# A change to a kernel

A Trainium2 kernel in raw Bass. Each change is traced through the code before it is run; then its result is given, and at the end why.

## The inputs

From the reference program:

~~~python
D_MODEL = 2048
BATCH = 1
SEQ = 256
DEPTH = 1
N_BRANCH = 4
BRANCH_WIDTH = D_MODEL // 4
LRU_WIDTH = BRANCH_WIDTH
LRU_BLOCKS = 8
LRU_BLOCK_DIM = LRU_WIDTH // LRU_BLOCKS
LRU_CONV = 4
LRU_C = 8.0
POOL_WIDTH = BRANCH_WIDTH
POOL_WINDOWS = (2, 4, 8, 16)
POOL_GROUPS = 4
POOL_GROUP_DIM = POOL_WIDTH // POOL_GROUPS
SCONV_WIDTH = BRANCH_WIDTH
SCONV_K = 3
ATTN_HEADS = 8
HEAD_DIM = BRANCH_WIDTH // ATTN_HEADS
ATTN_WIDTH = ATTN_HEADS * HEAD_DIM
Q_BLOCK = 128
D_FF = 4 * D_MODEL
EPS = 1e-6
IN_SIZES = (LRU_WIDTH, POOL_WIDTH, 3 * SCONV_WIDTH, 3 * ATTN_WIDTH, ATTN_HEADS, N_BRANCH * D_MODEL)
N_IN = sum(IN_SIZES)
HEAD_DIM_2 = 64
A_HEADS = 8
A_WIDTH = A_HEADS * HEAD_DIM_2
DILATED_PAIRS = ((128, 1), (512, 4), (2048, 16))
B_WIDTH = 512
CONV_WIDTH = 31
C_Q_HEADS = 16
C_KV_HEADS = 2
C_WIDTH = C_Q_HEADS * HEAD_DIM_2
C_WINDOW = 128
MIX_WIDTH = A_WIDTH + B_WIDTH + C_WIDTH
IN_WIDTH = sum(IN_WIDTHS)
D_FF_2 = -(-(8 * D_MODEL) // (3 * 256)) * 256
BLOCK = 128
def setup_inputs(seed=0):
    out = dict(first_inputs(seed))
    for name, value in second_inputs(seed + 1).items():
        if name != "x":
            out[name + "_2"] = value
    return out
def setup_inputs(seed=0):
    import zlib
    import numpy as np
    out = dict(_drawn_inputs(seed))
    spreads = {}
    factors = {'lru_br': 8.0,
     'lru_bi': 8.0,
     'q_norm_g': 4.522,
     'k_norm_g': 4.631,
     'norm1_g_2': 8.0,
     'a_q_g_2': 8.0,
     'a_k_g_2': 8.0,
     'conv_b_2': 26.001,
     'conv_ln_g_2': 45.395,
     'conv_ln_b_2': 43.936,
     'c_q_g_2': 8.0,
     'c_k_g_2': 8.0,
     'c_sinks_2': 129.716,
     'norm2_g_2': 6.291}
    for name, (base, spread) in spreads.items():
        noise = np.random.default_rng([zlib.crc32(name.encode()), seed]).standard_normal(out[name].shape)
        drawn = base * np.exp(spread * noise) if base else spread * noise
        out[name] = __import__('jax').numpy.asarray(drawn.astype(out[name].dtype))
    for name, factor in factors.items():
        out[name] = (out[name] * factor).astype(out[name].dtype)
    return out
~~~

## The kernel

This version passes the check below. Parts that the changes do not touch are left out, as marked.

~~~python
from contextlib import ExitStack
import numpy as np
import concourse.bass as bass
from concourse import mybir
F32 = mybir.dt.float32
F32R = mybir.dt.float32r
I32 = mybir.dt.int32
ALU = mybir.AluOpType
ACT = mybir.ActivationFunctionType
AX = mybir.AxisListType
P = 128
T = 256
# ... lines 13 to 15 left out
NW = 512
UK = 4
UN = KT // UK
RAW = 4
SPL = 2
HV = 2
# ... lines 22 to 65 left out
def build(nc, t, out):
    ctx = ExitStack()
    with ctx:
        sem = lambda name: ctx.enter_context(nc.semaphore(name))
# ... lines 70 to 74 left out
        raw = at("raw", 0, [P, RAW, UK, NW])
        whi = at("whi", 32, [P, SPL, UK, NW], F32R)
        wlo = at("wlo", 48, [P, SPL, UK, NW], F32R)
# ... lines 78 to 143 left out
        tp = ctx.enter_context(nc.psum_tensor("tp", [P, 2, NW], F32))
# ... lines 145 to 179 left out
        nsink = smalls2[:, 192:208]
        bn6 = smalls2[:, 208:220].rearrange("p (m c) -> p m c", m=MT)
        bn2 = smalls2[:, 220:224].rearrange("p (m c) -> p m c", m=MT)
        bn_var, bn_root, bn_inv = [smalls2[:, 224 + 2 * k:226 + 2 * k] for k in range(3)]
        landed = [sem(f"landed{s}") for s in range(RAW)]
        hi_split = sem("hi_split")
        lo_split = sem("lo_split")
        units_used = sem("units_used")
        read_act = sem("read_act")
        read_dve = sem("read_dve")
        turned = sem("turned")
        op_hi = sem("op_hi")
        op_lo = sem("op_lo")
        staged = sem("staged")
        x_in = [sem(f"x_in{j}") for j in range(UN)]
        x_back = [sem(f"x_back{j}") for j in range(UN)]
        gain_in = [sem(f"gain_in{n}") for n in range(1, 4)]
        sq_done = sem("sq_done")
        gain_landed, gain_turned, gain_ready = sem("gain_landed"), sem("gain_turned"), sem("gain_ready")
        msq_done, rms_done, rstd_done = sem("msq_done"), sem("rms_done"), sem("rstd_done")
        dve_own, pool_own = sem("dve_own"), sem("pool_own")
        consts, pads = sem("consts"), sem("pads")
        rc_ready = sem("rc_ready")
        rows_in, bc_in, f_in, sw_in = sem("rows_in"), sem("bc_in"), sem("f_in"), sem("sw_in")
        par_turned, par_ready = sem("par_turned"), sem("par_ready")
        stored = sem("stored")
        side_turned = sem("side_turned")
        side_read = sem("side_read")
        f_rows = sem("f_rows")
        u_ready, lru_mm, r_ready, g_ready, a_ready = (
            sem("u_ready"), sem("lru_mm"), sem("r_ready"), sem("g_ready"), sem("a_ready"))
        lam_abs, lam_exp = sem("lam_abs"), sem("lam_exp")
        c_ready, z_ready = sem("c_ready"), sem("z_ready")
        om_ready, root_ready, h_ready = sem("om_ready"), sem("root_ready"), sem("h_ready")
        gu_ready, asq_ready = sem("gu_ready"), sem("asq_ready")
        pooled, pool_mm, sc_ready, sc_gated = sem("pooled"), sem("pool_mm"), sem("sc_ready"), sem("sc_gated")
        y_hi, y_lo = sem("y_hi"), sem("y_lo")
        f_split, f_mm, f_tok, f_abs, f_exp, f_log, f_cum, cum_mm = [
            sem("f_" + n) for n in ("split", "mm", "tok", "abs", "exp", "log", "cum", "cumm")]
        head_sq, head_sum, head_root, head_scaled, aug_done = [
            sem("head_" + n) for n in ("sq", "sum", "root", "scaled", "aug")]
        qk_done, s_ready, max_ready, p_ready, p_scaled, p_turned, pT_ready, pv_done = [
            sem("at_" + n) for n in ("qk", "s", "max", "p", "scaled", "turn", "pT", "pv")]
        tp_full = [sem(f"tp_full{b}") for b in range(2)]
        tp_free = [sem(f"tp_free{b}") for b in range(2)]
        h2_sq, h2_sum, h2_root, h2_scaled = [
            sem("h2_" + n) for n in ("sq", "sum", "root", "scaled")]
        glu_ready, conv_dve = sem("glu_ready"), sem("conv_dve")
        tap_made = sem("tap_made")
        tap_added = sem("tap_added")
        ln_var, ln_root, ln_done = sem("ln_var"), sem("ln_root"), sem("ln_done")
        mix_hi, conf_hi, conf_lo = sem("mix_hi"), sem("conf_hi"), sem("conf_lo")
        masks_raw, mults_ready, masks_ready = sem("masks_raw"), sem("mults_ready"), sem("masks_ready")
        sink_arg, sink_exp = sem("sink_arg"), sem("sink_exp")
        pads2, silu_done = sem("pads2"), sem("silu_done")
        k_zero = sem("k_zero")
        merged_ready = sem("merged_ready")
        class Chain:
            def __init__(self, eng, s):
                self.eng, self.s, self.n = eng, s, 0
            def mark(self, ins):
                ins.then_inc(self.s, 1)
                self.n += 1
                return self.n
            def need(self, n):
                self.eng.wait_ge(self.s, n)
            def done(self, ins):
                self.need(self.mark(ins))
        block = ctx.enter_context(nc.Block())
        def rows_of(w):
            return w.rearrange("(k p) n -> p k n", p=P)
        w_in = rows_of(t["w_in"][0])
        w_br = rows_of(t["w_branch"][0].rearrange("b w n -> (b w) n"))
        w_out = rows_of(t["w_out"][0])
        w_up = rows_of(t["w_mlp_up"][0])
        w_dn = rows_of(t["w_mlp_down"][0])
        w_in2, w_out2, w_gate2, w_up2, w_dn2 = [
            rows_of(t[n][0]) for n in ("w_in_2", "w_out_2", "w_gate_2", "w_up_2", "w_down_2")]
        def load_unit(eng, group, j, w, kt, col, cols=NW):
            if not (isinstance(group, int) and group == 0):
# ... lines 260 to 286 stand in the diff
                        eng.matmul(acc[:, pair, m, 0:cols], hi[:, kt + i, m * P:(m + 1) * P], whi[:, s, i, 0:cols],
# ... lines 288 to 293 stand in the diff
                        mm = eng.matmul(acc[:, pair, m, 0:cols], hi[:, kt + i, m * P:(m + 1) * P], wlo[:, s, i, 0:cols],
                                        start=False, stop=last and i == UK - 1)
            mm.then_inc(units_used, 1)
        def pair_free(eng, run, i=0, runs_a=0, runs_d=0):
            if run < 2:
                return
            who = READERS[run - 2]
            count = readers_before(run - 1, who)
            step = runs_a if who == "A" else runs_d
            eng.wait_ge(read_act if who == "A" else read_dve, count * MT + (i * (step * MT) if step else 0))
        def turn(eng, src, before):
            for m in range(MT):
                if not (isinstance(before, int) and before == 0):
                    eng.wait_ge(op_lo, before + m - 1)
                for c in range(CT):
                    tr = eng.transpose(tp[:, m, c * P:(c + 1) * P], src(m, c), ident[:, :])
                tr.then_inc(turned, 1)
        def turned_hi(eng, before, hi, kt):
            for m in range(MT):
                eng.wait_ge(turned, turns(before) + m + 1)
                eng.activation(hi[:, kt:kt + CT, m * P:(m + 1) * P],
                               tp[:, m].rearrange("p (c t) -> p c t", c=CT), ACT.Copy).then_inc(op_hi, 1)
        def turned_lo(eng, before, hi, lo, kt):
            for m in range(MT):
                eng.wait_ge(op_hi, before + m + 1)
                eng.tensor_tensor(lo[:, kt:kt + CT, m * P:(m + 1) * P],
                                  tp[:, m].rearrange("p (c t) -> p c t", c=CT),
                                  hi[:, kt:kt + CT, m * P:(m + 1) * P].bitcast(F32),
                                  ALU.subtract).then_inc(op_lo, 1)
        G_GATE0, G_LOOP, G_OUT, G_UP0, G_DLOOP, G_DLAST = 8, 13, 28, 32, 36, 60
        R_GATE0, R_LOOP, R_OUT, R_UP0, R_DLOOP, R_DLAST = 8, 16, 40, 44, 48, 72
        T_XN, T_YD, T_MERGED, T_XN2, T_HID, T_XN3 = 0, 8, 10, 18, 26, 58
        def turns(before):
            return before if before <= T_YD else before - MT
        G_HEAD2, G_OUT2, G_PAIR0, G_LOOP2 = 64, 72, 76, 85
        R_HEAD2, R_OUT2, R_PAIR0, R_DOWN0, R_LOOP2 = 76, 84, 96, 102, 106
        T_XN4, T_HID2 = 66, 74
        LOOP2_RUNS, LOOP2_UNITS = 12, 12 * UN
        OUT2 = ([(K_WIN0, n, True, True) for n in range(UN)]
                + [(k, n + m, k == K_CONV, k == K_WIN1) for n in (0, 2) for k in (K_CONV, K_WIN1) for m in range(2)]
                + [(K_DIL, n, True, True) for n in range(UN)])
        def out2_run(u):
            return R_OUT2 + (u if u < UN else UN + OUT2[u][1] if u < 3 * UN else u - UN)
        TAPS_DVE = [0, 2, 4, 6, 6, 6, 6, 6, 6, 7, 7, 8, 8, 8, 8, 8, 8, 8]
        TAPS_ACT = [8, 9, 10, 11, 12, 13, 13, 13, 14, 15, 17, 19, 21, 23, 24, 26, 28, CONV_TAPS]
        Y_STEP = 9 + len(TAPS_DVE)
        CONF_STEP = Y_STEP + 8
        TP0 = ["h0"] + [f"o{a}{m}" for a in (1, 2, 3) for m in range(MT)]
        TP1 = ["h1", "q10", "q11", "k1", "q20", "q21", "y0", "y1", "q30", "q31", "n0", "k30", "n1", "k31"]
        def tp_use(name):
            b = int(name in TP1)
            return b, (TP0, TP1)[b].index(name)
        A0 = [35, 20, 26, 33]
        OUT_STEP = [12, 12, 12, 11]
        class Attention:
            def __init__(self, set_, q, k, v, out, bufs, stats, masks, sinks=None):
                self.set, self.q, self.k, self.v, self.out = set_, q, k, v, out
                self.scores, self.probs, self.probsT = bufs
                self.negmax, self.rowsum, self.rinv = stats
                self.mask, self.sinks = masks, sinks
                self.first = set_ * len(GROUPS)
                self.cols = set_ * MT * HEADS
        attentions = [Attention(
            0, lambda h: qT[0:AUG, h, :], lambda h: kT[0:AUG, h, :], lambda h, kt: v_sb[:, kt, h * HD:(h + 1) * HD],
            lambda tile: tp[:, tile], (scores, probs, probsT), (negmax, rowsum, rinv), mask)]
        def windowed(a):
            return Attention(
                a, lambda h: q2T[:, a - 1, h // 2, :], lambda h: kw[:, a - 1, h % 2, :],
                lambda h, kt: kv_tok[:, kt, P + (a - 1) * HD:P + a * HD], lambda tile: tp[:, 0],
                (scores2, probs2[:3], probsT2), [x[:, a - 1] for x in (negmax2, rowsum2, rinv2)], win_mask,
                (nsink[:, (a - 1) * HEADS:a * HEADS], sink_e[:, a - 1]))
        attentions += [windowed(1), windowed(2), Attention(
            3, lambda h: q2T[:, 0, h // 2, :], lambda h: kd[:, h // 2, h % 2, :],
            lambda h, kt: vd_sb[:, kt, h * HD:(h + 1) * HD], lambda tile: tp[:, 0],
            (scores2, probs2[:2] + probs2[3:], probsT2), [x[:, 2] for x in (negmax2, rowsum2, rinv2)], dil_mask)]
        NORMS2 = [(HEAD2.index(I2_CQ0), q_tok[:, 0], R_CQG, W), (HEAD2.index(I2_CKV), kv_tok[:, :, 0:P], R_CKG, P),
                  (HEAD2.index(I2_CQ1), q_tok[:, 1], R_CQG, W), (HEAD2.index(I2_AQ), q_tok[:, 0], R_AQG, W),
                  (HEAD2.index(I2_AK), k_tok[:, :, :], R_AKG, W)]
        TURNS2 = {15: ("q10", 0, q_tok[:, 0], 0), 16: ("q11", 0, q_tok[:, 0], 1),
                  24: ("q20", 2, q_tok[:, 1], 0), 25: ("q21", 2, q_tok[:, 1], 1),
# ... lines 374 to 383 left out
        def chunk(n, width=NW):
            return slice(n * width, (n + 1) * width) if isinstance(n, int) else bass.ds(n * width, width)
        @block.sync
        def _(sp):
# ... lines 388 to 411 left out
            for j in range(UN):
                sp.dma_start(xres[:, :, chunk(j)],
                             t["x"][0].rearrange("(m p) d -> p m d", p=P)[:, :, chunk(j)]).then_inc(x_in[j], 16)
                load_unit(sp, 0, j, w_in, UK * j, HEAD1[0])
            rows_load()
            for r, col in enumerate(HEAD1[1:]):
                for j in range(UN):
                    load_unit(sp, r + 1, j, w_in, UK * j, col)
                    if r == 0 and j < 3:
                        (forget_load, broadcast_load, group_weights_load)[j]()
            for k in range(NB):
                for j in range(UN):
                    load_unit(sp, G_GATE0 + k, j, w_in, UK * j, IN_GATE + k * D)
            for k in range(NB):
                load_unit(sp, G_GATE0 + NB, k, w_br, CT * k, 0)
            for i in range(3):
                for k in range(NB):
                    for j in range(UN):
                        load_unit(sp, G_LOOP + k + i * 5, j, w_in, UK * j, i * NW + (IN_GATE + k * D + NW))
                for k in range(NB):
                    load_unit(sp, G_LOOP + NB + i * 5, k, w_br, CT * k, i * NW + NW)
            for n in range(UN):
                for j in range(UN):
                    load_unit(sp, G_OUT + n, j, w_out, UK * j, n * NW)
            for c in range(UN):
                for j in range(UN):
                    load_unit(sp, G_UP0 + c, j, w_up, UK * j, c * NW)
            def down_loads(g, q):
                for n in range(UN):
                    for j in range(UN):
                        load_unit(sp, g + n, j, w_dn[:, q * KT:(q + 1) * KT] if isinstance(q, int) else
                                  w_dn[:, bass.ds(q * KT, KT)], UK * j, n * NW)
            for i in range(3):
                down_loads(G_DLOOP + i * 8, i)
                for c in range(UN):
                    for j in range(UN):
                        load_unit(sp, G_DLOOP + UN + c + i * 8, j, w_up, UK * j, i * D + (D + c * NW))
            down_loads(G_DLAST, 3)
            for r, col in enumerate(HEAD2):
                for j in range(UN):
                    load_unit(sp, G_HEAD2 + r, j, w_in2, UK * j, col, head2_cols(col))
            for u, (kt, n, _, _) in enumerate(OUT2):
                load_unit(sp, G_OUT2 + u // UN, u % UN, w_out2, kt, n * NW)
            def pair_loads(g, col):
                for w in (w_gate2, w_up2):
                    for j in range(UN):
                        load_unit(sp, g, j, w, UK * j, col)
# ... lines 459 to 461 left out
            for n in range(UN):
                for k in range(CH2_FIRST):
                    u = n * CH2_FIRST + k
                    load_unit(sp, G_PAIR0 + 2 * CH2_FIRST + u // UN, u % UN, w_dn2, UK * k, n * NW)
            for i in range(2):
                for c in range(CH2_LOOP):
                    pair_loads(i * LOOP2_RUNS + (G_LOOP2 + 2 * c), i * (CH2_LOOP * NW) + (CH2_FIRST + c) * NW)
                for n in range(UN):
                    for j in range(UN):
                        rows = w_dn2[:, bass.ds(i * (CH2_LOOP * CT) + CH2_FIRST * CT, CH2_LOOP * CT)]
                        load_unit(sp, i * LOOP2_RUNS + (G_LOOP2 + 2 * CH2_LOOP + n), j, rows, UK * j, n * NW)
# ... lines 473 to 478 left out
        def _(pool):
# ... lines 480 to 504 left out
            for g in range(CT):
# ... lines 506 to 513 left out
                pool.tensor_tensor(xpT[:, g, PP:], dst[:, PP:], xpT[:, g, PP:], ALU.subtract).then_inc(pooled, 1)
# ... lines 515 to 593 left out
        def _(act):
            def evac(run, out, func=ACT.Copy, done=None, cols=NW):
                act.wait_ge(units_used, UN * (run + 1) if done is None else done)
                for m in range(MT):
                    act.activation(out(m), acc[:, run % 2, m, 0:cols], func, scale=rstd[:, m:m + 1]).then_inc(read_act, 1)
            def relu_evac(run, done):
                evac(run, lambda m: stage[:, m, :], ACT.Relu, done)
            def side_copy(n, out):
                act.wait_ge(side_turned, n + 1)
                rows = out.shape[0]
                act.activation(out, tp[0:rows, n % 2].rearrange("p (c t) -> p c t", c=CT), ACT.Copy).then_inc(side_read, 1)
# ... lines 605 to 635 left out
            def copy_probsT(a, g):
# ... lines 637 to 639 left out
                act.activation(a.probsT[g % 2][:, :], sd[:, 1, :], ACT.Copy).then_inc(pT_ready, 1)
            def mixed_hi(a, tile, hi, kt, done):
                act.wait_ge(pv_done, pairs_before(a, tile))
                act.activation(hi[:, kt:kt + CT, tile * P:(tile + 1) * P],
                               a.out(tile).rearrange("p (c t) -> p c t", c=CT), ACT.Copy).then_inc(done, 1)
# ... lines 645 to 656 left out
            def first_hi(j):
                for b in range(2):
                    act.wait_ge(turned, T_XN + j * MT + b + 1)
                    for c in range(2):
                        k = j * CT + 2 * b + c
                        ins = act.activation(opA_hi[:, k, :], tp[:, b, c * T:(c + 1) * T], ACT.Copy,
# ... lines 663 to 666 left out
            act.activation(gain_col[:, :], sd[:, 0, 0:KT], ACT.Copy).then_inc(gain_ready, 1)
# ... lines 668 to 673 left out
            def side(s):
                if s == 3:
                    act.wait_ge(f_in, 16)
                    act.activation(f_hi[:, :, :], f_raw[:, :, :], ACT.Copy).then_inc(f_split, 1)
                if s == 4:
# ... lines 679 to 681 left out
                    act.activation(par[:, :, :], sd[:, 0, 0:CT * NPAR].rearrange("p (c r) -> p c r", c=CT),
                                   ACT.Copy).then_inc(par_ready, 1)
                if s == 5:
                    act.wait_ge(f_mm, 1)
                    act.activation(f_heads[0:HEADS, :], sd[0:HEADS, 1, 0:T], ACT.Copy).then_inc(f_rows, 1)
                if s == 6:
                    act.wait_ge(f_mm, 2)
                    for m in range(MT):
                        act.activation(ftok[:, m * HEADS:(m + 1) * HEADS], sd[:, 1, T + m * HEADS:T + (m + 1) * HEADS],
                                       ACT.Copy, scale=rstd[:, m:m + 1]).then_inc(f_tok, 1)
# ... lines 692 to 726 left out
                if s == 25:
                    act.wait_ge(h_ready, CT)
                    act.activation(opB_hi[:, 0:CT, :], lru_u[:, :, :], ACT.Copy).then_inc(y_hi, 1)
                if s == 26:
                    head_root_of(0)
                    act.wait_ge(pool_mm, 1)
                    for c in range(CT):
                        act.activation(opB_hi[:, CT + c, :], sd[:, c // 2, (c % 2) * T:(c % 2 + 1) * T], ACT.Copy,
# ... lines 735 to 740 left out
                if s == 31:
                    act.wait_ge(sc_gated, 1)
                    act.activation(opB_hi[:, 2 * CT:3 * CT, :], lru_z[:, :, :], ACT.Copy).then_inc(y_hi, 1)
                if s == 32:
                    evac(7, lambda m: v_sb[:, m, :])
                if s in (33, 34):
# ... lines 747 to 749 left out
                    for half in range(2):
                        side_copy(8 + 2 * m + half, qT[0:AUG, half * CT:(half + 1) * CT, m * P:(m + 1) * P])
                if s in (35, 36):
                    m = s - 35
                    for half in range(2):
                        side_copy(12 + 2 * m + half, kT[0:AUG, half * CT:(half + 1) * CT, m * P:(m + 1) * P])
# ... lines 756 to 837 left out
            def evac2(r, out, func=ACT.Copy):
                evac(R_HEAD2 + r, out, func, (G_HEAD2 + r + 1) * UN, head2_cols(HEAD2[r]))
            def tp_copy(name, out, scale=1.0):
                b, n = tp_use(name)
                act.wait_ge(tp_full[b], n + 1)
                act.activation(out, tp[:, b].rearrange("p (c t) -> p c t", c=CT), ACT.Copy,
# ... lines 844 to 847 left out
            def keys_copy(name, out, norm):
# ... lines 849 to 851 left out
                for e in range(2):
                    rows = slice(e * HD, (e + 1) * HD)
# ... lines 854 to 856 left out
                    ins = act.activation(dst, src, ACT.Copy, scale=head_gain(norm)[rows])
# ... lines 858 to 867 left out
            def side2(s):
# ... lines 869 to 901 left out
                if s == CONF_STEP:
                    act.activation(opA_hi[:, K_CONV:K_CONV + CT, :], silT[:, :, :], ACT.Copy).then_inc(conf_hi, 1)
# ... lines 904 to 913 left out
                if 10 <= s < 9 + len(TAPS_ACT):
                    for k in range(TAPS_ACT[s - 10], TAPS_ACT[s - 9]):
# ... lines 916 to 922 left out
                        for c in range(CT):
                            act.activation(tap_ring[:, e % 2, c, :], hT[:, c, k:k + T], ACT.Copy,
# ... lines 925 to 927 left out
                if s % UN == 0 and 0 < s <= 8 * UN:
# ... lines 929 to 933 left out
                    evac2(r, EVAC2[r], ACT.Sigmoid if r == 1 else ACT.Copy)
# ... lines 935 to 977 left out
        def _(pe):
            def products(group, run, j, hi, lo, kt, mid=None):
                if j == 0:
                    pair_free(pe, run)
                unit_products(pe, group, j, run % 2, hi, lo, kt, j == 0, j == UN - 1, mid=mid)
# ... lines 983 to 997 left out
            def aug_turn(n, aug, m):
                for half in range(2):
                    side_turn(n + half, [aug[:, m * HEADS + half * CT + c, :] for c in range(CT)])
# ... lines 1001 to 1120 left out
            def mid(s):
                if s == 0:
                    xn_turn(1)
                attention_mid(attentions[0], s)
# ... lines 1125 to 1131 left out
            for r in range(12):
                for j in range(UN):
# ... lines 1134 to 1137 left out
                    products(r, r, j, opA_hi, opA_lo, UK * j, lambda: mid(r * UN + j))
# ... lines 1139 to 1149 left out
            def gate_turn(i, last=False):
                for k in range(NB):
                    for j in range(UN):
                        if j == 0:
                            pair_free(pe, R_LOOP + k, i, NB, NB)
                        unit_products(pe, G_LOOP + k + i * 5, j, k % 2, opA_hi, opA_lo, UK * j, j == 0, j == UN - 1)
# ... lines 1156 to 1163 left out
            for n in range(UN):
                for j in range(UN):
                    if n == 0:
                        xn_ready(j, T_MERGED)
                    products(G_OUT + n, R_OUT + n, j, opA_hi, opA_lo, UK * j)
# ... lines 1169 to 1172 left out
            for c in range(UN):
                for j in range(UN):
                    if c == 0:
                        xn_ready(j, T_XN2)
                    products(G_UP0 + c, R_UP0 + c, j, opB_hi, opB_lo, UK * j)
# ... lines 1178 to 1182 left out
            for i in range(3):
                for r in range(2 * UN):
                    down = r < UN
                    for j in range(UN):
# ... lines 1187 to 1190 left out
                        unit_products(pe, i * (2 * UN) + G_DLOOP + r, j, r % 2, opA_hi if down else opB_hi,
                                      opA_lo if down else opB_lo, UK * j, j == 0, j == UN - 1)
# ... lines 1193 to 1197 left out
            for n in range(UN):
                for j in range(UN):
                    if n == 0:
                        xn_ready(j, T_HID + 12 * MT)
                    products(G_DLAST + n, R_DLAST + n, j, opA_hi, opA_lo, UK * j)
# ... lines 1203 to 1262 left out
            for r, col in enumerate(HEAD2):
                for j in range(UN):
# ... lines 1265 to 1268 left out
                    unit_products(pe, G_HEAD2 + r, j, r % 2, opB_hi, opB_lo, UK * j, j == 0, j == UN - 1, head2_cols(col),
                                  lambda: mid2(r * UN + j))
                    side2(r * UN + j)
            for u, (kt, n, first, last) in enumerate(OUT2):
# ... lines 1273 to 1279 left out
                unit_products(pe, G_OUT2 + u // UN, u % UN, run % 2, opA_hi, opA_lo, kt, first, last,
                              mid=lambda: mid2(8 * UN + u))
# ... lines 1282 to 1285 left out
            for r in range(2 * CH2_FIRST):
                for j in range(UN):
                    if r == 0:
                        xn_ready(j, T_XN4)
                    products(G_PAIR0 + r, R_PAIR0 + r, j, opB_hi, opB_lo, UK * j)
# ... lines 1291 to 1294 left out
            for n in range(UN):
                for k in range(CH2_FIRST):
# ... lines 1297 to 1301 left out
                    unit_products(pe, G_PAIR0 + 2 * CH2_FIRST + u // UN, u % UN, n % 2, opA_hi, opA_lo, UK * k,
# ... lines 1303 to 1305 left out
            for i in range(2):
                for r in range(LOOP2_RUNS):
# ... lines 1308 to 1310 left out
                    for j in range(UN):
# ... lines 1312 to 1315 left out
                        unit_products(pe, i * LOOP2_RUNS + (G_LOOP2 + r), j, r % 2, opB_hi if pairs else opA_hi,
                                      opB_lo if pairs else opA_lo, UK * j, j == 0, j == UN - 1)
# ... lines 1318 to 1320 left out
        def _(dve):
            own = Chain(dve, dve_own)
            def first_lo(j):
                for b in range(2):
                    dve.wait_ge(op_hi, T_XN + j * MT + b + 1)
                    for c in range(2):
                        k = j * CT + 2 * b + c
                        ins = dve.scalar_tensor_tensor(opA_lo[:, k, :], tp[:, b, c * T:(c + 1) * T], gain_col[:, k:k + 1],
                                                       opA_hi[:, k, :].bitcast(F32), ALU.mult, ALU.subtract)
# ... lines 1330 to 1382 left out
            def score_step(a, g):
# ... lines 1384 to 1386 left out
                if a.first + g:
                    dve.wait_ge(p_ready, a.cols + c)
# ... lines 1389 to 1401 left out
                dve.tensor_tensor(a.sinks[1][:, c:c + n], a.negmax[:, c:c + n], floor, ALU.subtract).then_inc(sink_arg, 1)
            def scale_probs(a, g):
                tile, heads = GROUPS[g]
                width, n, c = (tile + 1) * P, len(heads), first_column(g)
                cols = slice(c, c + n)
                dve.wait_ge(p_ready, a.cols + c + n)
                if a.sinks:
                    dve.wait_ge(sink_exp, a.first - len(GROUPS) + g + 1)
                    own.done(dve.tensor_tensor(a.rowsum[:, cols], a.rowsum[:, cols], a.sinks[1][:, cols], ALU.add))
                own.done(dve.reciprocal(a.rinv[:, cols], a.rowsum[:, cols]))
                p = a.probs[g % 3][:, :].rearrange("p (h k) -> p h k", k=width)
                dve.tensor_tensor(p, p, a.rinv[:, cols].unsqueeze(2).to_broadcast([P, n, width]),
                                  ALU.mult).then_inc(p_scaled, 1)
            def mixed_lo(a, tile, hi, lo, kt):
                k, tokens = slice(kt, kt + CT), slice(tile * P, (tile + 1) * P)
# ... lines 1417 to 1420 left out
                dve.tensor_tensor(lo[:, k, tokens], a.out(tile).rearrange("p (c t) -> p c t", c=CT),
                                  hi[:, k, tokens].bitcast(F32), ALU.subtract).then_inc(
# ... lines 1423 to 1436 left out
            def side(s):
                if s == 3:
                    dve.wait_ge(f_split, 1)
                    dve.tensor_tensor(f_lo[:, :, :], f_raw[:, :, :], f_hi[:, :, :].bitcast(F32), ALU.subtract).then_inc(f_split, 1)
# ... lines 1441 to 1516 left out
                if s == 26:
                    taps(lru_z, zT, R_SC, 2, 3, SC_TAPS, sc_ready)
                    dve.wait_ge(y_hi, 1)
                    dve.tensor_tensor(opB_lo[:, 0:CT, :], lru_u[:, :, :], opB_hi[:, 0:CT, :].bitcast(F32),
                                      ALU.subtract).then_inc(y_lo, 1)
                if s == 27:
                    head_scale(0, q_aug, B_QG)
                if s == 28:
                    dve.wait_ge(y_hi, 1 + CT)
                    for c in range(CT):
                        dve.scalar_tensor_tensor(opB_lo[:, CT + c, :], sd[:, c // 2, (c % 2) * T:(c % 2 + 1) * T],
                                                 par[:, c, R_PSCALE:R_PSCALE + 1],
                                                 opB_hi[:, CT + c, :].bitcast(F32), ALU.mult, ALU.subtract).then_inc(y_lo, 1)
# ... lines 1530 to 1533 left out
                if s == 32:
                    dve.wait_ge(y_hi, 2 + CT)
                    dve.tensor_tensor(opB_lo[:, 2 * CT:3 * CT, :], lru_z[:, :, :], opB_hi[:, 2 * CT:3 * CT, :].bitcast(F32),
                                      ALU.subtract).then_inc(y_lo, 1)
# ... lines 1538 to 1660 left out
            def side2(s):
# ... lines 1662 to 1719 left out
                if s == Y_STEP + 4:
                    dve.wait_ge(ln_root, 1)
                    own.done(dve.reciprocal(bn_inv[:, :], bn_root[:, :]))
                    for m in range(MT):
                        dve.tensor_scalar(y_tok[:, m, :], y_tok[:, m, :], bn2[:, m, 0:1], bn_inv[:, m:m + 1],
                                          ALU.subtract, ALU.mult).then_inc(ln_done, 1)
                if s == CONF_STEP:
                    dve.wait_ge(conf_hi, 1)
                    dve.tensor_tensor(opA_lo[:, K_CONV:K_CONV + CT, :], silT[:, :, :],
                                      opA_hi[:, K_CONV:K_CONV + CT, :].bitcast(F32), ALU.subtract).then_inc(conf_lo, 1)
# ... lines 1730 to 1797 left out
~~~

## The check

Each version is built for the chip and then run in the instruction-level simulator with its race detector on. The run must end, and the outputs must be finite and agree with the reference within bounds. A version can fail by a data race, a semaphore race, a deadlock, NaN or inf, wrong values, a read of memory that it has not written, or a refusal by the build. The simulator fills memory that was never written with NaN and refuses most reads of bytes that still belong to an earlier tile. The race detector takes semaphore waits and drains, with what follows from them, as order. Queue order serves between TensorE's matmuls and transposes, except in the row-tile case below; on another engine it does not order a compute instruction's write after an earlier compute instruction's read, whatever the distance. It also counts as data races, when nothing orders them, two engines on one PSUM bank and 32-partition quadrant, reads included; two matmuls from different row tiles of one tiling mode into one bank and quadrant; and two Pool instructions in which different Q7 cores both read or both write the same 16 partitions, the cores being counted from each operand's start partition. A wait on an engine's compute instruction covers its earlier compute instructions. Most reads of SBUF or PSUM bytes last written under another tensor's name are refused, padding included.

## Change 1, to the kernel above

~~~diff
--- before.py
+++ after.py
@@ -260,27 +260,29 @@
                 eng.wait_ge(lo_split, group * (UN * HV) + (j - RAW + 1) * HV)
             src = w[:, kt:kt + UK, col:col + cols] if isinstance(col, int) else w[:, kt:kt + UK, bass.ds(col, cols)]
             eng.dma_start(raw[:, j, :, 0:cols], src).then_inc(landed[j], 16)
-        halves = [slice(h * (UK // HV), (h + 1) * (UK // HV)) for h in range(HV)]
+        def parts(group):
+            n = UK // HV if group == 0 else UK
+            return [slice(k, k + n) for k in range(0, UK, n)]
+        def share(k):
+            return (k.stop - k.start) * HV // UK
         def hi_unit(eng, group, j, cols=NW):
             eng.wait_ge(landed[j], group * 16 + 16)
             if not (isinstance(group, int) and group == 0 and j < SPL):
                 eng.wait_ge(units_used, group * UN + j - SPL + 1)
-            for half in range(HV):
-                k = halves[half]
-                eng.activation(whi[:, j % SPL, k, 0:cols], raw[:, j, k, 0:cols], ACT.Copy).then_inc(hi_split, 1)
+            for k in parts(group):
+                eng.activation(whi[:, j % SPL, k, 0:cols], raw[:, j, k, 0:cols], ACT.Copy).then_inc(hi_split, share(k))
         def lo_unit(eng, group, j, cols=NW):
-            for half in range(HV):
-                k = halves[half]
-                eng.wait_ge(hi_split, group * (UN * HV) + j * HV + half + 1)
+            for k in parts(group):
+                eng.wait_ge(hi_split, group * (UN * HV) + j * HV + k.stop * HV // UK)
                 eng.tensor_tensor(wlo[:, j % SPL, k, 0:cols], raw[:, j, k, 0:cols],
-                                  whi[:, j % SPL, k, 0:cols].bitcast(F32), ALU.subtract).then_inc(lo_split, 1)
+                                  whi[:, j % SPL, k, 0:cols].bitcast(F32), ALU.subtract).then_inc(lo_split, share(k))
         def unit_products(eng, group, j, pair, hi, lo, kt, first, last, cols=NW, mid=None):
             s = j % SPL
-            for half in range(HV):
-                if mid and half:
+            for k in parts(group):
+                if mid and k.start:
                     mid()
-                done = group * (UN * HV) + j * HV + half + 1
-                tiles = range(half * (UK // HV), (half + 1) * (UK // HV))
+                done = group * (UN * HV) + j * HV + k.stop * HV // UK
+                tiles = range(k.start, k.stop)
                 eng.wait_ge(hi_split, done)
                 for i in tiles:
                     for m in range(MT):
@@ -288,6 +290,8 @@
                                    start=first and i == 0, stop=False)
                         eng.matmul(acc[:, pair, m, 0:cols], lo[:, kt + i, m * P:(m + 1) * P], whi[:, s, i, 0:cols],
                                    start=False, stop=False)
+                if mid and k == slice(0, UK):
+                    mid()
                 eng.wait_ge(lo_split, done)
                 for i in tiles:
                     for m in range(MT):
~~~

### Trace

1. The diff, in order.
   - `halves` goes. `parts(group)` gives slices (0,2) and (2,4) for group 0 and the single slice (0,4) for any other group. `share(k)` gives the increment for a slice.
   - `hi_unit` alters ACT's writes to `whi`, its reads of `raw`, and its increments of `hi_split`.
   - `lo_unit` alters DVE's reads of `raw` and `whi`, its writes to `wlo`, its wait on `hi_split`, and its increments of `lo_split`.
   - `unit_products` alters the PE loop over slices, the tiles per slice, the value `done`, and the place of `mid()`.
   - The last hunk calls `mid()` after the `whi` matmuls and before the `lo_split` wait, when the slice is the whole unit.

2. Constants: UK = 4, HV = 2, SPL = 2, RAW = 4. The loads take units j = 0..3 for a group, which fits UN = KT // UK = 4 with D = 2048. So `UN * HV` = 8.

3. Is `group == 0` a Python truth? The printed callers pass `r`, `G_GATE0 + k`, `G_LOOP + k + i * 5`, `i * LOOP2_RUNS + (G_LOOP2 + r)`, with `i` and `r` from `range`. All are ints, so `parts` decides the same way on ACT, DVE and PE for one group. Calls of `hi_unit` and `lo_unit` stand in left-out lines; their `group` argument is not visible.

4. Semaphore totals. Group 0, j = 0: slice (0,2) has share 2*2//4 = 1, slice (2,4) has 1. Waits: 0 + 0 + 2*2//4 = 1, then 4*2//4 = 2. They match the increments. At j = 3 the second wait is 6 + 2 = 8, the total after four units.
   Group 1, j = 0: one instruction, share 4*2//4 = 2, total 10; the wait is 8 + 0 + 2 = 10. Group 13, j = 2: before it 13*8 + 4 = 108, after it 110; the wait is 104 + 4 + 2 = 110. For the final unit of any group g, the total becomes 8g + 8 and `done` is 8g + 6 + 2. Every unit still adds 2, so absolute counts elsewhere keep their meaning. `hi_split` is raised only by ACT and `lo_split` only by DVE in the printed lines, so no second source can meet a wait.

5. Is an increment of 2 legal on a compute instruction? `then_inc(hi_split, share(k))` gives 2 outside group 0, and the other compute increments printed are all 1. The Trainium skill's front page lists compute semaphores as incrementing by 1, set against 16 for DMA. That list does not state that an engine update carrying another immediate is refused, and `then_inc` takes a count as its argument. No printed line rejects it. This remains a residual risk of a build refusal, not a found fault.

6. Slot reuse of `raw`. The kept wait is `eng.wait_ge(lo_split, group * (UN * HV) + (j - RAW + 1) * HV)`. Group 1, j = 0: 8 - 6 = 2, which is unit 0 fully subtracted. Group 2, j = 1: 16 - 4 = 12, which is unit 5 (group 1, j = 1) finished, since units 0..5 give 12. Unit 5 raises its count in one step at its completion. ACT's read of that `raw` slot precedes it through the `hi_split` wait in `lo_unit`. Ordered.

7. Slot reuse of `whi`. Group 1, j = 0 waits `units_used` at 4 - 2 + 1 = 3, so units 0..2 are used; slot 0 was last unit 2. `mm.then_inc(units_used, 1)` stands after the loop, so it rides on the last `wlo` matmul of the last slice, which follows every `whi` matmul in PE order. The Trainium skill's TensorE page says matmuls complete in program order. DVE's read of `whi` for unit 2 is covered because PE waited `lo_split` for it before that matmul.
   For `wlo`, DVE's write for unit 4 follows its `hi_split` wait of 10, and ACT raised that after `units_used` reached 3. PE's reads of `wlo` slot 0 in unit 2 are therefore past.

8. Operand shapes. `whi[:, s, (0,4), 0:cols]` is 4 tiles by up to 512, at most 2048 elements per partition, F32R out of F32 in SBUF. It doubles a dimension of an operand that already had it. The ScalarE page allows 64K free elements. The DVE operand is the same SBUF shape, and `bitcast(F32)` keeps 4-byte elements. `cols` below 512 only shortens the inner run. No new memory is allocated.

9. Accumulation. `start=first and i == 0` now sees i = 0..3 in one pass, so exactly one start per (pair, m) bank as before. `stop=last and i == UK - 1` falls at i = 3 in the `wlo` pass. The `lo`-times-`whi` and `hi`-times-`wlo` products cover i = 0..3 once each; only the order of sums changes, within fp32 rounding. A `mid()` between the passes leaves the `acc` bits alone if it writes other banks: `tp` is a separate PSUM tensor, and the earlier placement also sat inside an open `acc` group.

10. How often is `mid` called? Group 0: slice (0,2) has start 0 and is not `slice(0, UK)`; slice (2,4) has start 2, so one call, in the old place. `mid(0)`, which does `xn_turn(1)`, is therefore unmoved. Other groups: start 0 gives no early call, `k == slice(0, 4)` is true, so one call. No step is lost or doubled.

11. Can the moved `mid` deadlock? Formerly `mid(s)` ran once the first halves of hi and lo for unit s were done. Now it needs all of hi for unit s and no lo of unit s. The full hi instruction needs only the landing and `units_used` for units up to s - 2, which PE has passed. In the old code ACT issued both halves back to back in one `hi_unit`, so no ACT side work stood between them. DVE's `lo_unit(s)` waits only `hi_split`. PE demands less of DVE ahead of `mid`, and the following `lo_split` wait is on work not behind `mid` unless DVE already was before. No cycle arises.

12. Does the moved `mid` lose an order? The old first-half `lo_split` wait covered all DVE work issued before `lo_unit(s)`. Now, at `mid(s)`, PE holds only the lo wait of unit s - 1. A write by `mid` to PSUM that DVE read just before `lo_unit(s)` needs its own wait. Conversely, ACT coverage grows.
    Printed pieces: `tp_copy` waits on `tp_full`, with `tp_free` per bank beside it, and attention has `s_ready`, `max_ready`, `p_scaled`, `pT_ready`, `pv_done`. `scale_probs` raises `p_scaled`, and `copy_probsT` raises `pT_ready`. The waits inside `attention_mid` and `mid2` are left out, so whether each names its semaphore is not shown. For the `sd` bank, the pool read by DVE at side 28 lies well before the A0 value of 35, so lo waits of intermediate units cover it if A0[0] marks the first attention step. No printed access loses its only order.

13. Other users of `halves`: none in the printed lines; the left-out ones cannot be checked. `share` and `parts` are read at call time and nothing printed rebinds them.

14. Weighing. Counts, slots, accumulation and the call count of `mid` all close. What stays open is the increment by 2 and an unseen `mid` that leaned on the first-half `lo_split` wait; a data race there would be the likeliest failure. The riskiest new access is `mid`'s PSUM write ahead of the unit's lo wait; only the handshake family above stands in the printed lines, and the closing wait itself is unseen. For the split itself, `eng.wait_ge(lo_split, done)` with `done` = 8g + 2j + 2 closes the reads of `wlo`. The forecast is that this version passes.

Verdict before the run: it passes the check (chance of passing: 77 in 100).

### Result

The version passed the check. It also gave the right result on a Trainium2 chip.

## Why change 1 passed

A near version failed with a data race:

~~~text
PsumBankConflict: PSUM bank conflict (core 0): Activation READ(tp) and the earlier PE WRITE(tp) both use PSUM bank 4, partitions 0-31, and nothing orders them: the earlier instruction is PE instruction #59 and engine Activation is only synchronized with PE instructions through #39.
Prior Instruction I-3653 :  PE Matmult out=[dt.float32@tp_set+384:[[1024, 128], [1, 128]]] in=[dt.float32@ident_60_set:[[128, 128], [1, 128]], dt.float32@xres_56_set+2688:[[4096, 128], [1, 128]]] start_tensor_calc=True stop_tensor_calc=True is_transpose=True tile_size=(128, 128) tile_position=(0, 0)  update:S[turned]++1
[cut]
~~~

From that version to this one:

~~~diff
--- before.py
+++ after.py
@@ -280,4 +280,6 @@
             s = j % SPL
             for k in parts(group):
+                if mid and k.start:
+                    mid()
                 done = group * (UN * HV) + j * HV + k.stop * HV // UK
                 tiles = range(k.start, k.stop)
@@ -289,5 +291,5 @@
                         eng.matmul(acc[:, pair, m, 0:cols], lo[:, kt + i, m * P:(m + 1) * P], whi[:, s, i, 0:cols],
                                    start=False, stop=False)
-                if mid:
+                if mid and k == slice(0, UK):
                     mid()
                 eng.wait_ge(lo_split, done)
~~~

The change could most easily break in group 0, the only group that `parts(group)` still cuts in two. There `unit_products` passes its loop twice per unit, but `mid` must run once. `if mid and k.start:` fires only for the slice (2,4), and `if mid and k == slice(0, UK):` only for a whole unit, so each unit gets one call.

The near version has a bare `if mid:` between the two matmul passes, so group 0 calls `mid` twice per unit. `mid(0)` does `xn_turn(1)`, which is thus issued twice, the first time earlier than before. The message fits this. Offset 2688 in `xres`, with a row of 2048 per token tile, is token tile 1, column 640, which is k = 5 of j = 1. `tp`+384 is b = 0.

Likely, by the printed loops (`xn_turn` itself is left out), #39 ends the first call's b = 0. Four transposes of b = 1, four `wlo` matmuls, eight `whi` matmuls and four repeated transposes then give #59. ACT's wait on `turned` was met by the first copy, so nothing orders its `tp` read with the second. The check and the PSUM page both forbid two engines on one bank and quadrant unordered.

The trace in hindsight. The forecast was right. Step 10 decided it: group 0 gets one call "in the old place", other groups one call, so "No step is lost or doubled". That is just what the near version broke. Steps 4, 6 and 7 recount correctly: 10 for group 1's first unit, 110 for group 13 at j = 2, 12 and 3 for the slot waits. 

Step 12 rested on left-out waits in `attention_mid` and `mid2`, step 3 on left-out `hi_unit` and `lo_unit` calls, step 13 on left-out lines. The pass settles step 5's doubt about an increment of 2, and for the checker step 12's doubt about the moved `mid`. The chip run gave the right result; it does not by itself prove every ordering.

To carry over. When a loop's trip count becomes dependent on the group and a callback inside it issues work that raises semaphores, count the callback's calls for each trip count: a repeated call adds increments and rewrites a buffer whose reader waits only for the first.
